# A change to a kernel

A Trainium2 kernel in Tile. Each change is traced through the code before it is run; then its result is given, and at the end why.

## The inputs

From the reference program:

~~~python
D_MODEL = 1024
BATCH = 1
SEQ = 256
DEPTH = 2
N_MIXERS = 2
N_RET_LAYERS = (DEPTH + 1) // 2
N_MLA_LAYERS = DEPTH // 2
MIX_WIDTH = D_MODEL
MEM_LEN = 256
MEM_HEADS = 4
MEM_HEAD_DIM = 64
MEM_WIDTH = MEM_HEADS * MEM_HEAD_DIM
TOK_WIDTH = MIX_WIDTH - MEM_WIDTH
RET_HEADS = 6
RET_DK = 128
RET_DV = TOK_WIDTH // RET_HEADS
RET_CHUNK = 128
RET_IN = 4 * TOK_WIDTH + MEM_WIDTH
MLA_HEADS = 6
MLA_NOPE = 64
MLA_ROPE = 32
MLA_DV = TOK_WIDTH // MLA_HEADS
MLA_Q_RANK = 256
MLA_KV_RANK = 128
MLA_IN = MLA_Q_RANK + MLA_KV_RANK + MLA_ROPE + MEM_WIDTH
MLA_SCALE = (MLA_NOPE + MLA_ROPE) ** -0.5
Q_BLOCK = 128
D_FF = 2816
FFN_RES_WEIGHT = 0.5
ROPE_THETA = 10000.0
NORM_EPS = 1e-6
MIX_WIDTH_2 = D_MODEL
ATTN_HEADS = 8
ATTN_HEAD_DIM = 64
ATTN_DIM = ATTN_HEADS * ATTN_HEAD_DIM
CONV_DIM = D_MODEL // 4
CONV_WIDTH = 3
POOL_WINDOWS = (2, 4, 8, 16)
N_POOL_GROUPS = len(POOL_WINDOWS)
POOL_DIM = D_MODEL // 4
POOL_GD = POOL_DIM // N_POOL_GROUPS
RMS_EPS = 1e-6
def setup_inputs(seed=0):
    out = dict(first_inputs(seed))
    for name, value in second_inputs(seed + 1).items():
        if name != "x":
            out[name + "_2"] = value
    return out
def setup_inputs(seed=0):
    import zlib
    import numpy as np
    out = dict(_drawn_inputs(seed))
    spreads = {}
    factors = {'mem_norm': 6.028,
     'ret_head_norm': 7.554,
     'mla_q_norm': 4.536,
     'mla_kv_norm': 3.075,
     'pool_scale_2': 3.431}
    for name, (base, spread) in spreads.items():
        noise = np.random.default_rng([zlib.crc32(name.encode()), seed]).standard_normal(out[name].shape)
        drawn = base * np.exp(spread * noise) if base else spread * noise
        out[name] = __import__('jax').numpy.asarray(drawn.astype(out[name].dtype))
    for name, factor in factors.items():
        out[name] = (out[name] * factor).astype(out[name].dtype)
    return out
~~~

## The kernel

This version passes the check below. Parts that the changes do not touch are left out, as marked.

~~~python
import math
from contextlib import ExitStack
import concourse.bass as bass
import concourse.tile as tile
from concourse import mybir
from concourse.masks import make_identity
from concourse._compat import with_exitstack
F32 = mybir.dt.float32
F32R = mybir.dt.float32r
BF16 = mybir.dt.bfloat16
I32 = mybir.dt.int32
AF = mybir.ActivationFunctionType
# ... lines 13 to 15 left out
P = 128
D = 1024
KD = 8
S = 256
FF = 2816
NJ = FF // 256
EPS = 1e-6
NEG = -1.0e30
CH = 2048
# ... lines 25 to 31 stand in the diff
M2_ORDER = (3, 2, 0, 1)
@with_exitstack
def tile_kernel(ctx: ExitStack, tc: tile.TileContext, a: dict, out: bass.AP):
    nc = tc.nc
    V, A, G, TE = nc.vector, nc.scalar, nc.gpsimd, nc.tensor
    const = ctx.enter_context(tc.tile_pool(name="const", bufs=1))
    wraw = ctx.enter_context(tc.tile_pool(name="wraw", bufs=RAW))
    wsp = ctx.enter_context(tc.tile_pool(name="wsp", bufs=RING))
    st = ctx.enter_context(tc.tile_pool(name="st", bufs=6))
    txp = ctx.enter_context(tc.tile_pool(name="txp", bufs=2))
    psG = ctx.enter_context(tc.tile_pool(name="psG", bufs=2, space=PSUM))
    psT = ctx.enter_context(tc.tile_pool(name="psT", bufs=2, space=PSUM))
    psA = ctx.enter_context(tc.tile_pool(name="psA", bufs=1, space=PSUM))
    def f32(ap):
        return ap.bitcast(F32)
# ... lines 47 to 49 left out
    def add(key, parts, held=False):
        plan.append((key, parts, held))
    def plan_rows(key, w, lo, n, k0, nk, held=False):
        add(key, [((nk, n), 0, kpn(w)[:, k0:k0 + nk, lo:lo + n])], held)
# ... lines 54 to 56 left out
    def plan_gu(b, l, f, j):
        for hf in range(2):
            ks = slice(4 * hf, 4 * hf + 4)
            cs = slice(256 * j, 256 * j + 256)
# ... lines 61 to 69 left out
    def plan_dn(b, l, f, j, held=False):
# ... lines 71 to 87 left out
    def plan_ret():
        w = a["ret_w_in"][0]
        def blocks(name, lo):
            for hf in range(2):
                plan_rows(("ret", name, 0, hf), w, lo, 512, 4 * hf, 4)
            plan_rows(("ret", name, 1, 0), w, lo + 512, 256, 0, 8)
# ... lines 94 to 96 left out
        plan_rows(("ret", "qm"), w, 3072, 256, 0, 8)
        blocks("v", 1536)
        blocks("g", 2304)
        plan_out("ret_o", a["w_o"][0], RET_ORDER)
    def plan_mla():
        w = a["mla_w_in"][0]
# ... lines 103 to 112 stand in the diff
        for hf in range(2):
            plan_rows(("m2", "v", hf), w, 1024, 512, 4 * hf, 4)
        for name, lo in (("q0", 0), ("k0", 512), ("q1", 256), ("k1", 768),
                         ("p", 2304), ("c", 1792), ("h", 2048), ("b", 1536)):
            plan_rows(("m2", name), w, lo, 256, 0, 8)
# ... lines 118 to 131 left out
    ring, held = [], []
# ... lines 133 to 144 left out
        t = wraw.tile([P, CH], F32, tag="raw", name="raw")
        n = chunk_cols(i)
        for dims, pos, src in plan[i][1]:
# ... lines 148 to 156 left out
    def emit_unit():
# ... lines 158 to 166 left out
            split_t[i] = (where.tile([P, CH], F32R, tag="hi", name="hi", bufs=bufs),
                          where.tile([P, CH], F32R, tag="lo", name="lo", bufs=bufs))
        hi, lo = split_t[i]
# ... lines 170 to 172 left out
        cs = slice(c0, c1)
        A.copy(hi[:, cs], r[:, cs])
        V.tensor_tensor(out=lo[:, cs], in0=r[:, cs], in1=f32(hi[:, cs]), op=ALU.subtract)
# ... lines 176 to 184 left out
    def pump(units):
        cols = 1024 * units
        while cols > 0 and (cur["col"] or may_start()):
            emit_unit()
            cols -= cur["unit"]
    class Chunk:
        def __init__(self, key):
            i = cur["take"]
            assert plan[i][0] == key, (plan[i][0], key)
            cur["take"] += 1
            while cur["split"] <= i:
                assert cur["col"] or may_start(), key
                emit_unit()
            self.i, self.key = i, key
            self.hi, self.lo = split_t.pop(i)
            self.n = self.hi.shape[1]
        def free(self):
            released.add(self.i)
    def tform(po, xh, xl, k, t, ch, kk, cols, start, stop):
        ts = slice(P * t, P * t + P)
        if len(ch.hi.shape) == 4:
            wh = ch.hi[:, kk].rearrange("p s b -> p (s b)")
            wl = ch.lo[:, kk].rearrange("p s b -> p (s b)")
        else:
            wh, wl = ch.hi[:, kk, cols], ch.lo[:, kk, cols]
# ... lines 210 to 221 stand in the diff
        cs = slice(P * m, P * m + P)
        for k in range(KD):
            TE.matmul(po, lhsT=ch.hi[:, k, cs], rhs=xh[:, k, :], start=k == 0, stop=False)
            TE.matmul(po, lhsT=ch.hi[:, k, cs], rhs=xl[:, k, :], start=False, stop=False)
            TE.matmul(po, lhsT=ch.lo[:, k, cs], rhs=xh[:, k, :], start=False, stop=k == KD - 1)
    def out_part(acc, lh, ll, ch, k0, t, start, stop):
        ts = slice(P * t, P * t + P)
        cols = [slice(512 * n, 512 * n + 512) for n in range(2)]
        groups = [(n,) for n in range(2)] if stop else [(0, 1)]
        for ns in groups:
            for kk in range(ch.n):
# ... lines 233 to 237 left out
                for n in ns:
                    TE.matmul(acc[:, n, :], lhsT=lw, rhs=ch.hi[:, kk, cols[n]], start=False, stop=s1)
    def acc_tile(t):
        return psA.tile([P, 2, 512], F32, tag=f"acc{t}", name=f"acc{t}")
    def g_tile():
        return psG.tile([P, 512], F32, tag="g", name="g")
    def t_tile():
        return psT.tile([P, 512], F32, tag="tr", name="tr")
    def transpose(o, i):
        TE.transpose(o, i, ident[0:i.shape[0], 0:i.shape[0]])
    def split_to(hi, lo, src):
# ... lines 249 to 256 stand in the diff
    mhalf = const.tile([P, 8], F32, name="mhalf")
    gT = const.tile([P, KD, 25], F32, name="gT")
    sT = const.tile([P, 2, 16], F32, name="sT")
    cosr = const.tile([P, 2, 64], F32, name="cosr")
    sinr = const.tile([P, 2, 64], F32, name="sinr")
    cosm = const.tile([P, 2, 16], F32, name="cosm")
    sinm = const.tile([P, 2, 16], F32, name="sinm")
# ... lines 264 to 274 stand in the diff
        A.activation(junk, src, AF.Square, scale=1.0 / 32.0, accum_out=ms)
        return rsq(ms, name)
    def tx(t, src, gcol, xh, xl):
        ts = slice(P * t, P * t + P)
        for g in range(2):
            tr = t_tile()
            for i in range(4):
                k = 4 * g + i
                transpose(tr[:, P * i:P * i + P], src[:, P * k:P * k + P])
            tmp = txp.tile([P, 4, P], F32, tag="txtmp", name="txtmp", bufs=2)
            V.tensor_tensor(
                out=tmp, in0=tr.rearrange("p (k n) -> p k n", k=4),
                in1=gT[:, 4 * g:4 * g + 4, gcol:gcol + 1].to_broadcast([P, 4, P]), op=ALU.mult)
            split_to(xh[:, 4 * g:4 * g + 4, ts], xl[:, 4 * g:4 * g + 4, ts], tmp)
    def next_x(gcol):
        def fn(t):
# ... lines 291 to 296 stand in the diff
    def post(t, acc, weight, last=False):
        sc = math.sqrt(1.0 / (D * weight * weight))
        ms = st.tile([P, 2], F32, tag="ms2", name="ms2")
        m1 = st.tile([P, 1], F32, tag="m1", name="m1")
        r = st.tile([P, 1], F32, tag="rpost", name="rpost")
        fg = txp.tile([P, D], F32, tag="fg", name="fg", bufs=2)
        cols = [slice(512 * n, 512 * n + 512) for n in range(2)]
        for n in range(2):
            A.activation(junk[:, cols[n]], acc[:, n, :], AF.Square, scale=sc, accum_out=ms[:, n:n + 1])
            if n == 1:
                V.scalar_tensor_tensor(out=m1, in0=ms[:, 0:1], scalar=EPS / (weight * weight), in1=ms[:, 1:2],
# ... lines 308 to 317 left out
    def turn(src, nk, *dsts):
        n = src.shape[0]
        tr = t_tile()
        for k in range(nk):
            transpose(tr[:, n * k:n * k + n], src[:, P * k:P * k + P])
        tr = tr[:, 0:n * nk].rearrange("p (k r) -> p k r", k=nk)
        for dst, ks, rs in dsts:
# ... lines 325 to 328 left out
        A.dma_start(out=rows[0][0:12, :], in_=a["norm_g_2"].rearrange("l r d -> (l r) d"))
        for r0, n, src in ((CONV, 256, a["conv_w_2"].rearrange("l w c -> (l w) c")), (PSC, 256, a["pool_scale_2"]),
                           (QN, 256, a["mla_q_norm"]), (KVN, 128, a["mla_kv_norm"]),
                           (HN, 128, a["ret_head_norm"].rearrange("o h d -> (o h) d")),
                           (NS, D, a["mem_norm"].rearrange("(o d) -> o d", o=1))):
            A.dma_start(out=rows[1][r0:r0 + src.shape[0], 0:n], in_=src)
    def rest_of_rows():
        turn(rows[0][0:12, :], KD, (gT[:, :, 12:24], slice(0, KD), slice(0, 12)))
        turn(rows[1][0:NS + 1, :], KD, (sT, slice(0, 2), slice(0, NS)), (gT[:, :, 24:25], slice(0, KD), slice(NS, NS + 1)))
    with tc.tile_pool(name="pool0", bufs=1) as pool0:
# ... lines 339 to 341 left out
        A.dma_start(out=row, in_=a["norm_gains"].rearrange("l r d -> (l r) d"))
        emit_dma()
        nc.sync.dma_start(out=xs[1], in_=a["x"][0, P:S, :])
        emit_dma()
        V.memset(warm, 0.0)
# ... lines 347 to 352 stand in the diff
    def rope_tables(pool):
        A.dma_start(out=lgd, in_=a["ret_log_decay"].rearrange("o w h -> (o w h)").partition_broadcast(P))
        posi = pool.tile([P, 2], I32, name="posi", bufs=1)
        for t in range(2):
            A.dma_start(out=posi[:, t:t + 1], in_=a["positions"][0:1, P * t:P * t + P].rearrange("o p -> p o"))
        posf = pool.tile([P, 2], F32, name="posf", bufs=1)
        invf = pool.tile([P, 80], F32, name="invf", bufs=1)
        for i in range(64):
            G.memset(invf[:, i:i + 1], 1.0 / (10000.0 ** (2 * i / 128)))
# ... lines 362 to 369 stand in the diff
            magic = 12582912.0
            V.tensor_scalar(kk_, ang, 1.0 / TWO_PI, None, op0=ALU.mult)
            V.tensor_scalar(kk_, kk_, magic, None, op0=ALU.add)
            V.tensor_scalar(kk_, kk_, magic, None, op0=ALU.subtract)
            rem, parts = TWO_PI, []
            for _ in range(3):
                e = math.floor(math.log2(rem))
                c = math.floor(rem / 2.0 ** (e - 7)) * 2.0 ** (e - 7)
                parts.append(c)
                rem -= c
            parts.append(rem)
# ... lines 381 to 388 left out
            A.activation(sinm, ang[:, :, 64:80], AF.Sin)
            A.activation(cosr, kk_[:, :, 0:64], AF.Sin)
            A.activation(cosm, kk_[:, :, 64:80], AF.Sin)
        return rest
    def ffn(b, l, f, tx1, nxt, last=False, extra=None):
        row = 6 * l + (1 if f == 0 else 5)
        key = (b, l, f)
        with tc.tile_pool(name="ffn", bufs=2) as pool:
            cur["held"] = pool
            held.clear()
            load_pgain(row, b)
# ... lines 400 to 435 stand in the diff
                if j not in dc:
                    dc[j] = Chunk(("dn",) + key + (j,))
                if acc[t] is None:
                    acc[t] = acc_tile(t)
                out_part(acc[t], ah[j], al[j], dc[j], 0, t, j == 0, j == NJ - 1)
                if t == 1:
# ... lines 442 to 465 stand in the diff
                    load_rows()
# ... lines 467 to 481 stand in the diff
            dn(NJ - 3, 1, 0)
            dn(NJ - 2, 1, 0)
            if not last:
                nxt(0)
            dn(NJ - 1, 1, 0)
            post(1, acc[1], 0.5, last)
            cur["held"] = None
    def out_proj(key, mixh, mixl, order, nxt, before=None, fill=None):
        acc = [acc_tile(t) for t in range(2)]
        ch = [Chunk((key, order[0]))]
# ... lines 492 to 502 left out
        for i in range(1, 4):
            if i == 3:
                nxt(0)
                pump(4)
            out_part(acc[1], mixh, mixl, ch[i], 2 * order[i], 1, False, i == 3)
            ch[i].free()
        post(1, acc[1], 1.0)
        pump(4)
    class Memory:
        def __init__(self, l, pool, ep):
# ... lines 513 to 534 stand in the diff
        def kblk(self, m):
            if m == 0:
                self.c = Chunk(("mem", self.l, "k"))
                self.po = g_tile()
            block_s(self.po[:, S * m:S * m + S], self.c, m, self.h, self.lo)
            if m == 1:
                self.c.free()
                A.copy(self.kT, self.po.rearrange("p (m s) -> p m s", m=2))
    class MemAttn:
        def __init__(self, mem, qmT, scale, pool, tag, bufs, mixh, mixl):
            self.mem, self.qmT, self.scale, self.pool, self.tag, self.bufs = mem, qmT, scale, pool, tag, bufs
            self.mix = (mixh, mixl)
            self.p, self.pT = {}, {}
        def s(self, t):
            po = acc_tile(t)
            for pr in range(2):
                for e in range(2):
                    rs = slice(64 * e, 64 * e + 64)
                    TE.matmul(po[:, e, S * pr:S * pr + S], lhsT=self.qmT[rs, pr, P * t:P * t + P],
                              rhs=self.mem.kT[rs, pr, :], start=True, stop=True)
            nm = st.tile([P, 4], F32, tag="nm", name="nm")
            V.tensor_reduce(out=nm, in_=po.rearrange("p e (r s) -> p (e r) s", r=2), axis=AX.X, op=ALU.max)
            sc = self.scale[t]
            sm = st.tile([P, 4], F32, tag="sm", name="sm")
            if sc is None:
                V.tensor_scalar(nm, nm, -0.125, None, op0=ALU.mult)
                sc = 0.125
            else:
                V.tensor_scalar(nm, nm, sc, -1.0, op0=ALU.mult, op1=ALU.mult)
            p = self.pool.tile([P, 4, S], F32, tag=self.tag, name="mp", bufs=self.bufs)
            for h in range(4):
                A.activation(p[:, h, :], po[:, h // 2, S * (h % 2):S * (h % 2) + S], AF.Exp,
                             bias=nm[:, h:h + 1], scale=sc, accum_out=sm[:, h:h + 1])
            V.reciprocal(sm, sm)
            for h in range(4):
                V.tensor_scalar(p[:, h, :], p[:, h, :], sm[:, h:h + 1], None, op0=ALU.mult)
            self.p[t] = p
        def tr(self, t):
            p = self.p.pop(t)
            pT = self.pool.tile([P, 2, 4, P], F32, tag=self.tag, name="mpT", bufs=self.bufs)
            for m in range(2):
                q = t_tile()
                for h in range(4):
                    transpose(q[:, P * h:P * h + P], p[:, h, P * m:P * m + P])
                A.copy(pT[:, m], q.rearrange("p (h n) -> p h n", h=4))
            self.pT[t] = pT
        def o(self, t):
            pT = self.pT.pop(t)
            po = t_tile()
            for h in range(4):
                e, pr = h // 2, h % 2
                for m in range(2):
                    TE.matmul(po[64 * e:64 * e + 64, P * pr:P * pr + P],
                              lhsT=self.mem.v[:, m, P * pr + 64 * e:P * pr + 64 * e + 64],
                              rhs=pT[:, m, h, :], start=m == 0, stop=m == 1)
            ts = slice(P * t, P * t + P)
            split_to(self.mix[0][:, 6:8, ts], self.mix[1][:, 6:8, ts],
                     po[:, 0:2 * P].rearrange("p (k n) -> p k n", k=2))
    def retention(tx1, nxt):
        with tc.tile_pool(name="ret", bufs=1) as pool, ExitStack() as late:
# ... lines 595 to 601 left out
            qmT = pool.tile([P, 2, S], F32, name="qmT")
# ... lines 603 to 605 left out
            ep = early.enter_context(tc.tile_pool(name="ret_e", bufs=1))
            mem = Memory(0, pool, ep)
# ... lines 608 to 623 left out
            chunks, pos = {}, {}
# ... lines 625 to 640 left out
            def ev(name, b, t):
                po = pos.pop((name, b, t))
                nh, h0 = NH[b], H0[b]
                cs = slice(P * h0, P * h0 + P * nh)
                if name in "qk":
# ... lines 646 to 653 left out
                    G.tensor_tensor(out=qr[:, :, 0:64], in0=tcs[:, :, 0:64], in1=tsn[:, :, 64:128], op=ALU.subtract)
                    G.tensor_tensor(out=qr[:, :, 64:128], in0=tcs[:, :, 64:128], in1=tsn[:, :, 0:64], op=ALU.add)
                    def fin():
                        tr = t_tile()
                        for i in range(nh):
                            transpose(tr[:, P * i:P * i + P], qr[:, i, :])
                        dst = qT if name == "q" else kT
                        A.copy(dst[:, h0:h0 + nh, P * t:P * t + P],
                               tr[:, 0:P * nh].rearrange("p (h n) -> p h n", h=nh))
                    rope_q.append(fin)
                elif name == "v":
# ... lines 665 to 674 stand in the diff
            def sct(h):
                po = t_tile()
                for jt in range(2):
                    TE.matmul(po[:, S * jt:S * jt + S], lhsT=kT[:, h, P * jt:P * jt + P], rhs=qT[:, h, :],
                              start=True, stop=True)
                w = lp.tile([P, 2, S], F32, tag="sc", name="sc", bufs=6)
                d = dec.pop(h).rearrange("p b n -> p (b n)")
# ... lines 682 to 709 left out
            def ttok(t):
                for g in range(2):
                    tr = t_tile()
# ... lines 713 to 758 left out
            lp = late.enter_context(tc.tile_pool(name="ret_l", bufs=1))
            vt = [lp.tile([P, 768], F32, name=f"vt{t}") for t in range(2)]
            gs = [lp.tile([P, 768], F32, name=f"gs{t}") for t in range(2)]
# ... lines 762 to 773 left out
            ma = MemAttn(mem, qmT, rs8, pool, W4, NW4, None, None)
# ... lines 775 to 788 left out
            ma.tr(1)
            sct(4)
            sct(5)
            mixhl = pool.tile([P, 2, KD, S], F32R, tag="big", name="mixhl")
            mixh, mixl = mixhl[:, 0], mixhl[:, 1]
            mx["h"], mx["l"] = mixh, mixl
            ma.mix = (mixh, mixl)
            blk("g", 0, 0)
            ma.o(0)
            blk("g", 1, 0)
# ... lines 799 to 809 stand in the diff
            load_pgain(9, 0)
            early = ExitStack()
            qmT = pool.tile([P, 2, S], F32, name="qmT")
            qkT = pool.tile([P, 12, S], F32, name="qkT")
            qT, kT = qkT[0:96, 0:6], qkT[0:96, 6:12]
# ... lines 815 to 829 stand in the diff
            def cev(t):
                c = ep.tile([P, 416], F32, tag="c", name="c", bufs=2)
                A.activation(c, gps.pop("c"), AF.Copy, scale=rinv[t][:, 0:1])
                cs_[t] = c
                ms = st.tile([P, 2], F32, tag="msc", name="msc")
                A.activation(junk[:, 0:256], c[:, 0:256], AF.Square, scale=1.0 / 16.0, accum_out=ms[:, 0:1])
                A.activation(junk[:, 256:384], c[:, 256:384], AF.Square, scale=P ** -0.5, accum_out=ms[:, 1:2])
                r = rsq(ms, "rc")
# ... lines 838 to 848 left out
            def tcq(t):
                ts = slice(P * t, P * t + P)
                tr = t_tile()
# ... lines 852 to 859 left out
            def tqm(t):
                tr = t_tile()
# ... lines 862 to 865 left out
            def up(t):
# ... lines 867 to 878 left out
                for n in range(3):
                    o = akv[:, n, 0:384] if n < 2 else gkv[:, 0:384]
                    w = cu[1]
                    cs = slice(384 * n, 384 * n + 384)
# ... lines 883 to 922 left out
            def tqk(t):
                for src, dst in ((qf[t], qT), (kf[t], kT)):
                    for g in range(2):
                        tr = t_tile()
# ... lines 927 to 959 left out
            def so(t, hp):
                x = pT.pop((t, hp))
                po = t_tile()
                for e in range(2):
                    for m in range(2):
                        TE.matmul(po[:, P * e:P * e + P], lhsT=vt[m][:, 2 * hp + e, :], rhs=x[:, e, m, :],
                                  start=m == 0, stop=m == 1)
                ts = slice(P * t, P * t + P)
                split_to(mixh[:, 2 * hp:2 * hp + 2, ts], mixl[:, 2 * hp:2 * hp + 2, ts],
                         po[:, 0:2 * P].rearrange("p (k n) -> p k n", k=2))
            mem.load(0)
            mem.load(1)
            cmm(0)
            tx1()
# ... lines 974 to 982 stand in the diff
            qmblk(1)
# ... lines 984 to 1022 stand in the diff
            ch = {}
            def o_(i, t):
                c = MLA_ORDER[i]
                if i not in ch:
                    ch[i] = Chunk(("mla_o", c))
                out_part(acc[t], mixh, mixl, ch[i], 2 * c, t, i == 0, i == 3)
                if t == 1:
                    ch[i].free()
# ... lines 1031 to 1047 left out
            pump(3)
            o_(3, 1)
            post(1, acc[1], 1.0)
            pump(4)
    def mixer2(l, tx1, nxt):
        with tc.tile_pool(name="mix2", bufs=1) as pool:
            load_pgain(6 * l + 3, 1)
            qT = pool.tile([P, 4, S], F32, name="qT")
            kT = pool.tile([P, 4, S], F32, name="kT")
# ... lines 1057 to 1076 stand in the diff
                    G.affine_select(out=msk[:, c0:c0 + P], in_=msk[:, c0:c0 + P], compare_op=ALU.is_gt, fill=NEG,
                                    base=0, pattern=[[1, P]], channel_multiplier=-1)
                G.memset(bd, 0.0)
                for buf in (pad, s_a, s_b):
# ... lines 1081 to 1094 stand in the diff
                if not vc:
                    vc.extend(Chunk(("m2", "v", hf)) for hf in range(2))
                po = g_tile()
                block_t(po, t, vc)
                if t == 1:
                    for c in vc:
                        c.free()
                return po
            def vev(t, po):
                A.activation(vt[t], po, AF.Copy, scale=rinv[t][:, 0:1])
            def q0blk(t):
                if not qc:
                    qc.append(Chunk(("m2", "q0")))
                po = g_tile()[:, 0:256]
                block_t(po, t, qc)
                if t == 1:
                    qc[0].free()
                qsb[t] = pool.tile([P, 256], F32, tag="z", name="q0", bufs=3)
                V.tensor_scalar(qsb[t], po, rinv[t][:, 0:1], None, op0=ALU.mult)
            def tq0():
                tr = t_tile()
                for m in range(2):
# ... lines 1117 to 1130 stand in the diff
                c = Chunk(("m2", name))
                po = g_tile()
                for m in range(2):
                    block_s(po[:, S * m:S * m + S], c, m, xTh, xTl)
                c.free()
                return po.rearrange("p (m s) -> p m s", m=2)
            def scaled(name, dst, r=None):
                V.tensor_tensor(out=dst, in0=sblk(name), in1=bcn(rb if r is None else r), op=ALU.mult)
            zs, ls = {}, {}
            def zstep(i):
                po = acc_tile(i % 2)
                for e in range(2):
                    rs = slice(64 * e, 64 * e + 64)
                    TE.matmul(po[:, e, 0:256], lhsT=kT[rs, i, 0:P], rhs=qT[rs, i, :], start=True, stop=True)
                for e in range(2):
                    rs = slice(64 * e, 64 * e + 64)
# ... lines 1147 to 1168 stand in the diff
                z = zs.pop(i)
                po = t_tile()[:, 0:S]
                for e in range(2):
                    o = po[64 * e:64 * e + 64, :]
                    hs = slice(128 * i + 64 * e, 128 * i + 64 * e + 64)
# ... lines 1174 to 1179 stand in the diff
                G.tensor_tensor(out=s_b[:, 1, 2:f], in0=s_a[:, 1, 2:f], in1=s_a[:, 1, 0:f - 2], op=ALU.add)
                G.tensor_tensor(out=s_b[hi_, 0, 2:f], in0=s_a[hi_, 0, 2:f], in1=s_a[hi_, 0, 0:f - 2], op=ALU.add)
                G.tensor_copy(s_a[hi_, 0, :], s_b[hi_, 0, :])
                G.tensor_tensor(out=s_a[:, 1, 4:f], in0=s_b[:, 1, 4:f], in1=s_b[:, 1, 0:f - 4], op=ALU.add)
                G.tensor_tensor(out=s_b[hi_, 1, 8:f], in0=s_a[hi_, 1, 8:f], in1=s_a[hi_, 1, 0:f - 8], op=ALU.add)
                G.tensor_copy(s_a[hi_, 1, 16:f], s_b[hi_, 1, 16:f])
                G.tensor_tensor(out=s_a[:, :, 16:f], in0=s_a[:, :, 16:f], in1=rcnt, op=ALU.mult)
                G.tensor_tensor(out=s_a[:, :, 16:f], in0=s_a[:, :, 16:f], in1=pad[:, :, 16:f], op=ALU.subtract)
            def pool_maps():
                po = t_tile()
                for m in range(2):
                    TE.matmul(po[:, S * m:S * m + S], lhsT=bd[:, m, :], rhs=s_a[:, m, 16:f], start=True, stop=True)
                for m in range(2):
                    ps = sT[:, m, PSC + l:PSC + l + 1]
                    A.activation(mixh[:, 6 + m, :], po[:, S * m:S * m + S], AF.Copy, scale=ps)
                    V.scalar_tensor_tensor(out=mixl[:, 6 + m, :], in0=po[:, S * m:S * m + S], scalar=ps,
                                           in1=f32(mixh[:, 6 + m, :]), op0=ALU.mult, op1=ALU.subtract)
# ... lines 1197 to 1213 stand in the diff
            zstep(1)
# ... lines 1215 to 1237 stand in the diff
            for m in range(2):
                V.tensor_scalar(y[:, m, :], u[:, m, :], sT[:, m, cw + 2:cw + 3], None, op0=ALU.mult)
                for d in (1, 2):
                    V.scalar_tensor_tensor(out=y[:, m, d:S], in0=u[:, m, 0:S - d],
                                           scalar=sT[:, m, cw + 2 - d:cw + 3 - d], in1=y[:, m, d:S],
                                           op0=ALU.mult, op1=ALU.add)
            G.tensor_tensor(out=y, in0=y, in1=bcn(rb), op=ALU.mult)
# ... lines 1245 to 1247 left out
            split_to(mixh[:, 4:6, :], mixl[:, 4:6, :], u)
# ... lines 1249 to 1254 left out
    ffn(0, 0, 0, second(next_x(0)), n_, extra=rope_tables)
# ... lines 1256 to 1297 left out
~~~

## The check

Each version is built for the chip and then run in the instruction-level simulator with its race detector on. The run must end, and the outputs must be finite and agree with the reference within bounds. A version can fail by a data race, a semaphore race, a deadlock, NaN or inf, wrong values, a read of memory that it has not written, or a refusal by the build. The simulator fills memory that was never written with NaN and refuses most reads of bytes that still belong to an earlier tile. Tile gives a tile its slot at its first write; tiles of one tag take their slots in the order in which the code first writes them, while other ready work may be reordered; a deadlock over slots is found when the kernel is built.

## Change 1, to the kernel above

~~~diff
--- before.py
+++ after.py
@@ -25,7 +25,7 @@
 RING = 4
 RAW = 3
 HELD = 3
-UNIT = 1024
+NA = 3
 TWO_PI = 2.0 * math.pi
 RET_ORDER = (3, 0, 1, 2)
 MLA_ORDER = (3, 0, 1, 2)
@@ -103,10 +103,10 @@
         for hf in range(2):
             plan_rows(("mla", "c", hf), w, 0, 416, 4 * hf, 4)
         plan_rows(("mla", "qm"), w, 416, 256, 0, 8)
-        plan_rows(("mem", 1, "v"), a["mem_w_kv"][1], 256, 256, 0, 8)
+        plan_rows(("mem", 1, "k"), a["mem_w_kv"][1], 0, 256, 0, 8)
         plan_rows(("mla", "uq"), a["mla_w_uq"][0], 0, 576, 0, 2)
         plan_rows(("mla", "ukv"), a["mla_w_ukv"][0], 0, 1152, 0, 1)
-        plan_rows(("mem", 1, "k"), a["mem_w_kv"][1], 0, 256, 0, 8)
+        plan_rows(("mem", 1, "v"), a["mem_w_kv"][1], 256, 256, 0, 8)
         plan_out("mla_o", a["w_o"][1], MLA_ORDER)
     def plan_mix2(l):
         w = a["w_in_2"][l]
@@ -210,12 +210,14 @@
         TE.matmul(po, lhsT=xh[:, k, ts], rhs=wh, start=start, stop=False)
         TE.matmul(po, lhsT=xh[:, k, ts], rhs=wl, start=False, stop=False)
         TE.matmul(po, lhsT=xl[:, k, ts], rhs=wh, start=False, stop=stop)
-    def block_t(po, t, chunks, cols=slice(None), xh=None, xl=None):
+    def block_t(po, t, chunks, cols=slice(None), xh=None, xl=None, mid=None, at=3):
         xh, xl = (xTh, xTl) if xh is None else (xh, xl)
         n = sum(c.n for c in chunks)
         k = 0
         for c in chunks:
             for kk in range(c.n):
+                if mid and k == at:
+                    mid()
                 tform(po, xh, xl, k, t, c, kk, cols, k == 0, k == n - 1)
                 k += 1
     def block_s(po, ch, m, xh, xl):
@@ -249,8 +251,9 @@
         A.copy(hi, src)
         V.tensor_tensor(out=lo, in0=src, in1=f32(hi), op=ALU.subtract)
     xs = [const.tile([P, D], F32, name=f"x{t}") for t in range(2)]
-    xTh = const.tile([P, KD, S], F32R, name="xTh")
-    xTl = const.tile([P, KD, S], F32R, name="xTl")
+    xT = const.tile([P, KD, 2, S], F32R, name="xT")
+    xTh, xTl = xT[:, :, 0, :], xT[:, :, 1, :]
+    ones = const.tile([P, P], F32R, name="ones")
     junk = const.tile([P, D], BF16, name="junk")
     ident = const.tile([P, P], F32, name="ident")
     pgain = const.tile([P, D], F32, name="pgain")
@@ -264,11 +267,12 @@
     lgd = const.tile([P, 12], F32, name="lgd")
     CONV, PSC, QN, KVN, HN = 0, 6, 8, 9, 10
     rinv = [None, None]
+    rsq_at = [None]
     def rsq(ms, name):
         n = ms.shape[1]
         r = st.tile([P, 8], F32, tag="rsq", name=name, bufs=8)
         V.tensor_scalar(ms, ms, EPS, None, op0=ALU.add)
-        G.tensor_tensor(out=r[:, 0:n], in0=ms, in1=mhalf[:, 0:n], op=ALU.pow)
+        rsq_at[0] = G.tensor_tensor(out=r[:, 0:n], in0=ms, in1=mhalf[:, 0:n], op=ALU.pow)
         return r
     def x_stats(src, name="rinv"):
         ms = st.tile([P, 1], F32, tag="ms", name="ms")
@@ -291,6 +295,15 @@
             tx(t, xs[t], gcol, xTh, xTl)
             rinv[t] = x_stats(xs[t])
         return fn
+    def token_norms(pool):
+        po = t_tile()
+        rb = pool.tile([P, S], F32, tag="rb", name="rb", bufs=1)
+        for t in range(2):
+            dg = pool.tile([P, P], F32, tag="dg", name="dg", bufs=1)
+            V.tensor_scalar(dg, ident, rinv[t][:, 0:1], None, op0=ALU.mult)
+            TE.matmul(po[:, P * t:P * t + P], lhsT=f32(ones), rhs=dg, start=True, stop=True)
+        A.copy(rb, po[:, 0:S])
+        return rb
     def load_pgain(row, b):
         src = a["norm_gains" if b == 0 else "norm_g_2"].rearrange("l r d -> (l r) d")
         nc.sync.dma_start(out=pgain, in_=src[row, :].partition_broadcast(P))
@@ -347,6 +360,7 @@
         A.activation(warm, warm, AF.Silu)
         make_identity(nc, ident)
         G.memset(mhalf, -0.5)
+        G.memset(f32(ones), 1.0)
         with tc.high_priority():
             turn(row, KD, (gT[:, :, 0:12], slice(0, KD), slice(0, 12)))
             next_x(0)(0)
@@ -362,8 +376,8 @@
         for i in range(16):
             G.memset(invf[:, 64 + i:65 + i], 1.0 / (10000.0 ** (2 * i / 32)))
         def rest():
-            ang = pool.tile([P, 2, 80], F32, tag="sg", name="ang")
-            kk_ = pool.tile([P, 2, 80], F32, tag="sg", name="kk_")
+            ang = pool.tile([P, 2, 80], F32, tag="g", name="ang")
+            kk_ = pool.tile([P, 2, 80], F32, tag="g", name="kk_")
             V.tensor_copy(posf, posi)
             for t in range(2):
                 V.tensor_scalar(ang[:, t, :], invf, posf[:, t:t + 1], None, op0=ALU.mult)
@@ -400,36 +414,67 @@
             ah, al, av = {}, {}, {}
             gc, gp = {}, {}
             more = extra(pool) if extra else None
-            def gu_mm(j, t):
+            def gu_mm(j, t, mid=None):
                 if j not in gc:
                     gc[j] = [Chunk(("gu",) + key + (j, hf)) for hf in range(2)]
                 gp[j, t] = g_tile()
-                block_t(gp[j, t], t, gc[j])
+                block_t(gp[j, t], t, gc[j], mid=mid)
                 if t == 1:
                     for c in gc.pop(j):
                         c.free()
             def gu_ev(j, t):
                 po = gp.pop((j, t))
-                sg = pool.tile([P, 256], F32, tag="sg", name="sg")
+                if t == 0:
+                    av[j] = pool.tile([P, 2, S], F32, tag="v", name="av")
+                sg = pool.tile([P, 256], F32, tag="g", name="sg")
                 A.activation(sg, po[:, 0:256], AF.Silu, scale=rinv[t][:, 0:1])
-                v = pool.tile([P, 256], F32, tag="av", name="av", bufs=5)
-                V.scalar_tensor_tensor(out=v, in0=po[:, 256:512], scalar=rinv[t][:, 0:1], in1=sg,
+                V.scalar_tensor_tensor(out=av[j][:, t], in0=po[:, 256:512], scalar=rinv[t][:, 0:1], in1=sg,
                                        op0=ALU.mult, op1=ALU.mult)
-                av[j, t] = v
             def gu(j, t, units=3):
                 gu_mm(j, t)
                 gu_ev(j, t)
                 pump(units)
+            def parts(j, src):
+                ah[j] = pool.tile([P, 2, S], F32R, tag="ah", name="ah", bufs=NA)
+                al[j] = pool.tile([P, 2, S], F32R, tag="al", name="al", bufs=NA)
+                split_to(ah[j], al[j], src)
             def tr(j):
-                ah[j] = pool.tile([P, 2, S], F32R, tag="ah", name="ah", bufs=4)
-                al[j] = pool.tile([P, 2, S], F32R, tag="al", name="al", bufs=4)
+                v = av.pop(j)
                 p = t_tile()
                 for kk in range(2):
                     for t in range(2):
-                        transpose(p[:, S * kk + P * t:S * kk + P * t + P],
-                                  av[j, t][:, P * kk:P * kk + P])
-                split_to(ah[j], al[j], p.rearrange("p (k s) -> p k s", k=2))
-                del av[j, 0], av[j, 1]
+                        transpose(p[:, S * kk + P * t:S * kk + P * t + P], v[:, t, P * kk:P * kk + P])
+                parts(j, p.rearrange("p (k s) -> p k s", k=2))
+            def block(j, s, m):
+                po = (g_tile if s == 0 else t_tile)()
+                cs = slice(P * m, P * m + P)
+                for k in range(KD):
+                    c, kk = gc[j][k // 4], k % 4
+                    TE.matmul(po, lhsT=c.hi[:, kk, s, cs], rhs=xT[:, k].rearrange("p a n -> p (a n)"),
+                              start=k == 0, stop=False)
+                    TE.matmul(po[:, 0:S], lhsT=c.lo[:, kk, s, cs], rhs=xTh[:, k, :], start=False, stop=k == KD - 1)
+                return po
+            def gs(j, units=2):
+                gc[j] = [Chunk(("gu",) + key + (j, hf)) for hf in range(2)]
+                g = pool.tile([P, 2, S], F32, tag="g", name="g")
+                v = pool.tile([P, 2, S], F32, tag="v", name="v")
+                for m in range(2):
+                    po = block(j, 0, m)
+                    A.copy(g[:, m], po[:, S:2 * S])
+                    V.tensor_tensor(out=g[:, m], in0=po[:, 0:S], in1=g[:, m], op=ALU.add)
+                    V.tensor_tensor(out=g[:, m], in0=g[:, m], in1=rb, op=ALU.mult)
+                    A.activation(g[:, m], g[:, m], AF.Silu)
+                    G.tensor_tensor(out=g[:, m], in0=g[:, m], in1=rb, op=ALU.mult)
+                    pump(units)
+                    po = block(j, 1, m)
+                    A.copy(v[:, m], po[:, S:2 * S])
+                    V.tensor_tensor(out=v[:, m], in0=po[:, 0:S], in1=v[:, m], op=ALU.add)
+                    V.tensor_tensor(out=v[:, m], in0=v[:, m], in1=g[:, m], op=ALU.mult)
+                    if m == 1:
+                        for c in gc.pop(j):
+                            c.free()
+                    pump(units)
+                parts(j, v)
             acc = [None, None]
             dc = {}
             def dn(j, t, units=2):
@@ -442,24 +487,21 @@
                     dc.pop(j).free()
                 pump(units)
             gu_mm(0, 0)
-            if tx1:
-                tx1()
             gu_ev(0, 0)
-            gu(1, 0, 0)
+            gu_mm(1, 0, tx1)
+            gu_ev(1, 0)
             cur["unit"] = 1024
             gu(0, 1)
             gu(1, 1)
-            gu(2, 0)
+            rb = token_norms(pool)
+            gs(2)
             tr(0)
             tr(1)
-            gu(2, 1)
             for j in range(2):
                 dn(j, 0)
                 dn(j, 1)
             for j in range(3, NJ - 2):
-                gu(j, 0)
-                tr(j - 1)
-                gu(j, 1)
+                gs(j)
                 dn(j - 1, 0)
                 dn(j - 1, 1)
                 if more and j == 3:
@@ -467,15 +509,10 @@
                 if more and j == 4:
                     more()
                     rest_of_rows()
-            gu(NJ - 2, 0)
-            tr(NJ - 3)
-            gu(NJ - 2, 1)
+            gs(NJ - 2)
             cur["unit"] = 512
-            gu(NJ - 1, 0)
-            tr(NJ - 2)
-            gu(NJ - 1, 1, 4)
+            gs(NJ - 1)
             dn(NJ - 3, 0, 2)
-            tr(NJ - 1)
             dn(NJ - 2, 0, 2)
             dn(NJ - 1, 0, 0)
             post(0, acc[0], 0.5, last)
@@ -513,22 +550,22 @@
             self.l, self.ep = l, ep
             self.kT = pool.tile([P, 2, S], F32, name="mkT")
             self.v = pool.tile([P, 2, S], F32, name="mv")
-            self.h = ep.tile([P, KD, S], F32R, name="memTh")
-            self.lo = ep.tile([P, KD, S], F32R, name="memTl")
+            self.h = ep.tile([P, KD, S], F32R, tag="mixh", name="memTh")
+            self.lo = ep.tile([P, KD, S], F32R, tag="mixl", name="memTl")
             self.m = [None, None]
         def load(self, t):
             self.m[t] = txp.tile([P, D], F32, tag="fg", name="mem", bufs=2)
-            A.dma_start(out=self.m[t], in_=a["mem"][0, P * t:P * t + P, :])
+            (nc.sync if self.l == 0 else A).dma_start(out=self.m[t], in_=a["mem"][0, P * t:P * t + P, :])
         def norm(self, t):
             r = x_stats(self.m[t], "rmem")
             V.tensor_scalar(self.m[t], self.m[t], r[:, 0:1], None, op0=ALU.mult)
         def tx(self, t):
             tx(t, self.m[t], 24, self.h, self.lo)
-        def vblk(self, t):
+        def vblk(self, t, mid=None):
             if t == 0:
                 self.c = Chunk(("mem", self.l, "v"))
                 self.po = g_tile()
-            block_t(self.po[:, S * t:S * t + S], t, [self.c], xh=self.h, xl=self.lo)
+            block_t(self.po[:, S * t:S * t + S], t, [self.c], xh=self.h, xl=self.lo, mid=mid, at=6)
             if t == 1:
                 self.c.free()
                 A.copy(self.v, self.po.rearrange("p (m s) -> p m s", m=2))
@@ -665,10 +702,10 @@
                     A.activation(vt[t][:, cs], po, AF.Copy, scale=rinv[t][:, 0:1])
                 else:
                     A.activation(gs[t][:, cs], po, AF.Silu, scale=rinv[t][:, 0:1])
-            def blk(name, b, t):
+            def blk(name, b, t, units=4):
                 mm(name, b, t)
                 ev(name, b, t)
-                pump(4)
+                pump(units)
             def fin1():
                 rope_q.pop(0)()
             sc_ = {}
@@ -799,11 +836,13 @@
             yv(0)
             ma.o(1)
             ln(0)
-            blk("g", 0, 1)
+            blk("g", 0, 1, 0)
             yv(1)
-            blk("g", 1, 1)
+            blk("g", 1, 1, 0)
             ttok(0)
+            pump(2)
             ln(1)
+            pump(2)
             out_proj("ret_o", mixh, mixl, RET_ORDER, nxt, lambda t: t == 1 and ttok(1))
     def mla(tx1, nxt):
         with tc.tile_pool(name="mla", bufs=1) as pool, ExitStack() as late:
@@ -815,15 +854,15 @@
             vt = [pool.tile([P, 6, P], F32, name=f"vt{t}") for t in range(2)]
             ep = early.enter_context(tc.tile_pool(name="mla_e", bufs=1))
             cT = ep.tile([P, 2, 3, S], F32R, name="cT")
-            mem = Memory(1, pool, ep)
+            mem = Memory(1, pool, pool)
             cqm, cc, cu = [], [], []
             cs_, rq, rkv, qms = [None] * 2, [None] * 2, [None] * 2, [None] * 2
             gps = {}
-            def cmm(t):
+            def cmm(t, mid=None):
                 if not cc:
                     cc.extend(Chunk(("mla", "c", hf)) for hf in range(2))
                 gps["c"] = g_tile()[:, 0:416]
-                block_t(gps["c"], t, cc)
+                block_t(gps["c"], t, cc, mid=mid, at=6)
                 if t == 1:
                     for c in cc:
                         c.free()
@@ -974,9 +1013,8 @@
             cev(0)
             qmblk(0)
             mem.norm(0)
-            mem.tx(0)
             key_rope(0)
-            cmm(1)
+            cmm(1, lambda: mem.tx(0))
             cev(1)
             tcq(0)
             mem.norm(1)
@@ -984,39 +1022,40 @@
             key_rope(1)
             tqm(0)
             mem.tx(1)
-            mem.vblk(0)
             tcq(1)
+            mem.kblk(0)
             up(0)
-            mem.vblk(1)
             tqm(1)
             pump(4)
-            mem.kblk(0)
+            mem.kblk(1)
             up(1)
             tqk(0)
-            mem.kblk(1)
             pump(4)
             tqk(1)
             early.close()
             lp = late.enter_context(tc.tile_pool(name="mla_l", bufs=1))
-            mixh = lp.tile([P, KD, S], F32R, name="mixh")
-            mixl = lp.tile([P, KD, S], F32R, name="mixl")
-            ma = MemAttn(mem, qmT, [None, None], lp, "m4", 3, mixh, mixl)
+            ma = MemAttn(mem, qmT, [None, None], lp, "m4", 4, None, None)
             ma.s(0)
             s_(0, 0)
+            ma.s(1)
+            mem.vblk(0)
             s_(0, 1)
-            ma.s(1)
             ma.tr(0)
+            mixh = pool.tile([P, KD, S], F32R, tag="mixh", name="mixh")
+            mixl = pool.tile([P, KD, S], F32R, tag="mixl", name="mixl")
+            ma.mix = (mixh, mixl)
+            mem.vblk(1)
             st_(0, 0)
             s_(0, 2)
+            ma.tr(1)
+            ma.o(0)
             so(0, 0)
-            ma.o(0)
             st_(0, 1)
             s_(1, 0)
-            ma.tr(1)
+            ma.o(1)
             so(0, 1)
             st_(0, 2)
             s_(1, 1)
-            ma.o(1)
             so(0, 2)
             pump(4)
             acc = [acc_tile(t) for t in range(2)]
@@ -1057,20 +1096,17 @@
             vt = [pool.tile([P, 512], F32, name=f"vt{t}") for t in range(2)]
             mixh = pool.tile([P, KD, S], F32R, name="mixh")
             mixl = pool.tile([P, KD, S], F32R, name="mixl")
-            tri = pool.tile([P, P], F32, name="tri")
-            ones = pool.tile([P, P], F32, name="ones")
+            tri = pool.tile([P, P], F32R, name="tri")
             msk = pool.tile([P, 384], F32, name="msk")
             rcnt = pool.tile([P, 2, S], F32, name="rcnt")
             bd = pool.tile([P, 2, P], F32, name="bd")
             pad = pool.tile([P, 2, 16 + S], F32, name="pad")
             s_a = pool.tile([P, 2, 16 + S], F32, name="s_a")
             s_b = pool.tile([P, 2, 16 + S], F32, name="s_b")
-            rb = pool.tile([P, S], F32, name="rb")
             rb2 = pool.tile([P, S], F32, name="rb2")
             f = 16 + S
             def fixed():
-                G.memset(ones, 1.0)
-                G.affine_select(out=tri, in_=ones, compare_op=ALU.is_ge, fill=0.0, base=0,
+                G.affine_select(out=tri, in_=f32(ones), compare_op=ALU.is_ge, fill=0.0, base=0,
                                 pattern=[[-1, P]], channel_multiplier=1)
                 G.memset(msk, 0.0)
                 for c0 in (0, 256):
@@ -1081,14 +1117,12 @@
                     G.memset(buf[:, :, 0:16], 0.0)
                 for g in range(4):
                     rs = slice(64 * (g % 2), 64 * (g % 2) + 64)
-                    G.iota(rcnt[rs, g // 2, :], [[1, S]], base=1, channel_multiplier=0,
+                    G.memset(rcnt[rs, g // 2, 16:S], 0.5 ** (g + 1))
+                    G.iota(rcnt[rs, g // 2, 0:16], [[1, 16]], base=1, channel_multiplier=0,
                            allow_small_or_imprecise_dtypes=True)
-                    A.dma_start(out=bd[rs, g // 2, rs], in_=a["pool_w_2"][l, g])
-            def counts():
-                for g in range(4):
-                    rs = slice(64 * (g % 2), 64 * (g % 2) + 64)
-                    V.tensor_scalar(rcnt[rs, g // 2, :], rcnt[rs, g // 2, :], float(2 ** (g + 1)), None, op0=ALU.min)
-                V.reciprocal(rcnt, rcnt)
+                    G.tensor_scalar(rcnt[rs, g // 2, 0:16], rcnt[rs, g // 2, 0:16], float(2 ** (g + 1)), None,
+                                    op0=ALU.min)
+                    nc.sync.dma_start(out=bd[rs, g // 2, rs], in_=a["pool_w_2"][l, g])
             vc, qc = [], []
             qsb = [None, None]
             def vblk(t):
@@ -1117,14 +1151,6 @@
                     for t in range(2):
                         transpose(tr[:, S * m + P * t:S * m + P * t + P], qsb[t][:, P * m:P * m + P])
                 A.copy(qT[:, 0:2], tr.rearrange("p (m s) -> p m s", m=2))
-            def norms():
-                po = t_tile()
-                for t in range(2):
-                    dg = pool.tile([P, P], F32, tag="dg", name="dg", bufs=1)
-                    V.tensor_scalar(dg, ident, rinv[t][:, 0:1], None, op0=ALU.mult)
-                    TE.matmul(po[:, P * t:P * t + P], lhsT=ones, rhs=dg, start=True, stop=True)
-                A.copy(rb, po[:, 0:S])
-                G.tensor_tensor(out=rb2, in0=rb, in1=rb, op=ALU.mult)
             def bcn(r):
                 return r.unsqueeze(1).to_broadcast([P, 2, S])
             def sblk(name):
@@ -1147,22 +1173,29 @@
                     TE.matmul(po[:, e, 256:384], lhsT=kT[rs, i, P:2 * P], rhs=qT[rs, i, P:2 * P],
                               start=True, stop=True)
                 z = pool.tile([P, 2, 384], F32, tag="z", name="z", bufs=3)
-                w = pool.tile([P, 2, 384], F32, tag="w", name="w", bufs=3)
+                w = pool.tile([P, 2, 384], F32, tag="w", name="w", bufs=2)
                 V.scalar_tensor_tensor(out=z, in0=po[:, :, 0:384], scalar=0.125,
                                        in1=msk.unsqueeze(1).to_broadcast([P, 2, 384]), op0=ALU.mult, op1=ALU.add)
                 V.scalar_tensor_tensor(out=w, in0=z, scalar=-1.0, in1=z, op0=ALU.mult, op1=ALU.min)
                 A.activation(w, w, AF.Exp)
                 A.activation(w, w, AF.Ln, bias=1.0)
-                V.scalar_tensor_tensor(out=w, in0=z, scalar=0.0, in1=w, op0=ALU.max, op1=ALU.add)
                 zs[i], ls[i] = z, w
             def cstep(i):
                 z, w = zs.pop(i), ls.pop(i)
-                for e in range(2):
-                    po = t_tile()
-                    TE.matmul(po[:, 0:256], lhsT=tri, rhs=w[:, e, 0:256], start=True, stop=False)
-                    TE.matmul(po[:, 128:256], lhsT=ones, rhs=w[:, e, 256:384], start=False, stop=True)
-                    TE.matmul(po[:, 256:384], lhsT=tri, rhs=w[:, e, 256:384], start=True, stop=True)
-                    V.tensor_tensor(out=z[:, e, :], in0=z[:, e, :], in1=po[:, 0:384], op=ALU.subtract)
+                V.scalar_tensor_tensor(out=w, in0=z, scalar=0.0, in1=w, op0=ALU.max, op1=ALU.add)
+                wp = [pool.tile([P, 2, 384], F32R, tag=f"w{j}", name="wp", bufs=2 - j) for j in range(2)]
+                split_to(wp[0], wp[1], w)
+                ac = acc_tile(i % 2)
+                p0 = ac[:, 0, :].rearrange("p (e n) -> p e n", e=2)
+                p1 = ac[:, 1, 0:256].rearrange("p (e n) -> p e n", e=2)
+                for j in range(2):
+                    TE.matmul(p0, lhsT=tri, rhs=wp[j][:, :, 0:256], start=j == 0, stop=False)
+                for j in range(2):
+                    TE.matmul(p0[:, :, 128:256], lhsT=ones, rhs=wp[j][:, :, 256:384], start=False, stop=j == 1)
+                for j in range(2):
+                    TE.matmul(p1, lhsT=tri, rhs=wp[j][:, :, 256:384], start=j == 0, stop=j == 1)
+                V.tensor_tensor(out=z[:, :, 0:256], in0=z[:, :, 0:256], in1=p0, op=ALU.subtract)
+                V.tensor_tensor(out=z[:, :, 256:384], in0=z[:, :, 256:384], in1=p1, op=ALU.subtract)
                 A.activation(z, z, AF.Exp)
                 zs[i] = z
             def ostep(i):
@@ -1174,6 +1207,8 @@
                     TE.matmul(o, lhsT=vt[0][:, hs], rhs=z[:, e, 0:256], start=True, stop=False)
                     TE.matmul(o[:, P:S], lhsT=vt[1][:, hs], rhs=z[:, e, 256:384], start=False, stop=True)
                 split_to(mixh[:, i, :], mixl[:, i, :], po)
+            def counts():
+                V.reciprocal(rcnt[:, :, 0:16], rcnt[:, :, 0:16])
             def windows():
                 hi_ = slice(64, 128)
                 G.tensor_tensor(out=s_a[:, :, 1:f], in0=pad[:, :, 1:f], in1=pad[:, :, 0:f - 1], op=ALU.add)
@@ -1197,17 +1232,19 @@
             v0 = vblk(0)
             tx1()
             vev(0, v0)
-            fixed()
+            with tc.issue_after(rsq_at[0].ins):
+                fixed()
             q0blk(0)
             vev(1, vblk(1))
             pump(3)
             q0blk(1)
-            counts()
-            norms()
+            rb = token_norms(pool)
+            G.tensor_tensor(out=rb2, in0=rb, in1=rb, op=ALU.mult)
             pump(3)
             scaled("k0", kT[:, 0:2])
             tq0()
             pump(4)
+            tc.keep_in_program_order(A.preload_act_table_set("natural_log_exp_and_others"))
             zstep(0)
             scaled("q1", qT[:, 2:4])
             pump(4)
@@ -1215,23 +1252,24 @@
             scaled("k1", kT[:, 2:4])
             cstep(0)
             pump(4)
-            zstep(2)
+            counts()
             scaled("p", pad[:, :, 16:])
             windows()
+            zstep(2)
+            ostep(0)
             cstep(1)
-            ostep(0)
             pump(4)
-            zstep(3)
             gc = pool.tile([P, 2, S], F32, name="gc")
             scaled("c", gc, rb2)
+            zstep(3)
+            ostep(1)
             cstep(2)
-            ostep(1)
             pump(4)
             u = pool.tile([P, 2, S], F32, name="u")
             hv = sblk("h")
             V.tensor_tensor(out=u, in0=hv, in1=gc, op=ALU.mult)
+            ostep(2)
             cstep(3)
-            ostep(2)
             pump(4)
             y = gc
             cw = CONV + 3 * l
~~~

### Trace

1. The diff, hunk by hunk.
 - Constants: `UNIT` is replaced by `NA = 3`.
 - `plan_mla`: the mem "k" and "v" chunks swap places.
 - `block_t`: gains a `mid` callback at step `at`.
 - Const pool: `xTh`, `xTl` become views of one `xT [P, KD, 2, S]`; new `ones [P, P]` F32R.
 - `rsq`: stores its Pool instruction in `rsq_at`.
 - `token_norms(pool)`: one `tr` PSUM tile, tags `rb` and `dg`, bufs=1.
 - Start-up: memset of `f32(ones)`.
 - `rope_tables.rest`: tag `sg` becomes `g`.
 - `ffn`: `av[j]` becomes one `[P, 2, S]` tile of tag `v`; `sg` takes tag `g`; `ah`/`al` drop from 4 to 3 buffers; new `block` and `gs`; the order of calls changes.
 - `Memory`: tags `mixh`, `mixl`; load queue; `mid` in `vblk`.
 - `retention`: different pump counts.
 - `mla`: memory tiles live in `pool`, `mixh`/`mixl` share their tags, `m4` has 4 buffers, k before v.
 - `mixer2`: split `cstep` in F32R, shorter `rcnt`, `issue_after`, a table preload, reordered steps.

2. `block_t` with `mid`: `mid()` runs between two matmuls of one accumulation group. `gu_mm(1, 0, tx1)` has 8 k-steps, so `tx1` is emitted before k=3. Could its transposes clear the group's bits? They write `t_tile()` in `psT`, while the group lies in `psG`, and two live tiles never share a bank. The k-loop for t=0 reads only columns 0:128 of `xTh`, and `tx1` writes columns 128:256. Closed.

3. `xT` views: `block` uses `xT[:, k].rearrange("p a n -> p (a n)")` as a 512-column moving operand, hi then lo, which are contiguous. Output is 512 fp32, one bank. The first matmul starts the whole bank; the second adds the `c.lo` product to columns 0:256, whose bits were set by the first. Columns 256:512 then hold hi*xl and are added by `A.copy` plus `V.tensor_tensor`. Each `V` instruction has one PSUM input. The sum is hi*xh + lo*xh + hi*xl, as `tform` gives. Closed.

4. `ffn` slots. The pool is `tc.tile_pool(name="ffn", bufs=2)`, and tag `v` gives no `bufs`, so it has 2 slots. The calls in order are `gu_mm(0, 0)`, `gu_ev(0, 0)`, `gu_mm(1, 0, tx1)`, `gu_ev(1, 0)`, `gu(0, 1)`, `gu(1, 1)`, `rb = token_norms(pool)`, `gs(2)`, `tr(0)`, `tr(1)`.
 - `gu_ev(0, 0)` first writes `av[0]`: slot 1 of `v`.
 - `gu_ev(1, 0)` first writes `av[1]`: slot 2 of `v`.
 - `gu(0, 1)` and `gu(1, 1)` fill the second halves and allocate nothing of that tag.
 - The only readers of `av[0]` and `av[1]` are the transposes in `tr(0)` and `tr(1)`: `transpose(p[...], v[:, t, P * kk:P * kk + P])`. Both slots stay taken until those run.
 - `gs(2)` makes a third tile, `v = pool.tile([P, 2, S], F32, tag="v", name="v")`, first written by `A.copy(v[:, m], po[:, S:2 * S])` at m=0. It needs `av[0]`'s slot or `av[1]`'s.

5. Can the scheduler avoid a stall by running `tr(0)` ahead of that copy? The transposes need only `av[0]`, already complete, and their output `p = t_tile()`. Tag `tr` in `psT` has 2 buffers, so the order of first writes in that tag matters:
 - `token_norms`: its `po` is read by `A.copy(rb, po[:, 0:S])`; nothing blocks that, so its slot returns.
 - `gs(2)`, m=0: `block(2, 1, 0)` uses `t_tile`, because `(g_tile if s == 0 else t_tile)()` with s=1. Call this T1.
 - `gs(2)`, m=1: `block(2, 1, 1)` uses a second one, T2.
 - `tr(0)`: `p` is T3.
 Tiles of one tag are first written in code order, so T3 follows T1 and T2. With two slots T3 needs T1 or T2 released.

6. When is T1 released? Its accessors are the matmuls, `A.copy(v[:, m], po[:, S:2 * S])` and `V.tensor_tensor(out=v[:, m], in0=po[:, 0:S], in1=v[:, m], op=ALU.add)`. The copy needs a slot of tag `v`; the add needs the copy's result. T2 is read only by the same pair at m=1, into the same unplaced `v`. So:
 - `v` of `gs(2)` waits for `av[0]` (or `av[1]`) to be released.
 - `av[0]` waits for the `tr(0)` transposes, `av[1]` for those of `tr(1)`.
 - Those write T3 and T4, which wait for T1 or T2.
 - T1 and T2 wait for `v` of `gs(2)`.
 The cycle is closed. Reordering ready work does not help, since each member lacks a slot and none is ready.

7. Is there another way out? `av.pop(j)` in Python does not release a slot; a release waits for the accessors of the tile. `tx1`'s and `token_norms`' tiles are earlier and only free slots that T1 and T2 then take. The `g` tag is not involved: both `sg` tiles are read once and returned. In the old code `av` had 5 buffers of `[P, 256]`: `gu(2, 0)` came after four, took the fifth, and `tr(0)`, `tr(1)` came before `gu(2, 1)`. There the count fitted; here three tiles are wanted from two slots before the first reader. Later trips, `gs(3)` onward, hold one `v` at a time, since `parts(j, v)` reads it at the end of `gs`, so the cycle is only at `gs(2)`. It is met in the first `ffn` call.

8. `ah`/`al` with 3 buffers: `gs(2)` emits `parts(2)` first, then `tr(0)`, `tr(1)`: three tiles. `gs(3)` needs a fourth after `dn(0, ...)` and `dn(1, ...)`, which are emitted before it. At the tail, `parts(NJ - 1)` is the third with NJ-3 and NJ-2. Closed.

9. `mla`: the takes are c, qm, k, then `up`'s chunks, then v, as the new plan lists them. `memTh`/`memTl` are last read in `vblk(1)`; `mixh`/`mixl` are first written by `ma.o(0)`, later in code, so the shared slot frees in order. `m4`: two `p` and two `pT`, four slots. Closed; the bodies of `s_` and `st_` are left out.

10. `mixer2`: `cstep(i)` writes `p0`, one bank of the acc tile, and `p1` in the other. `p0` starts over all columns, and the `ones` product then adds to `[:, :, 128:256]`. `w0` has 2 buffers and `w1` 1, each read by its own step's matmuls. `tri` is written by `affine_select`, `ones` by the start-up memset, before use. The Trainium skill does not say whether a value set through an fp32 view may feed an F32R matmul; the verdict does not need it.

11. Weighing: the slot cycle of steps 4 to 6 holds on every schedule, in the first `ffn`, through tag `v` (2 slots) and tag `tr` (2 slots). Nothing else checked fails. The forecast is a deadlock over tile slots, found when the kernel is built.

Verdict before the run: it deadlocks (chance of passing: 4 in 100).

### Result

The version deadlocked.

~~~text
DeadlockException: Deadlock detected!
Tile v_467 (needed by I-515, InstTensorCopy from kernel.py::470) is waiting for a slot of tag 'v' (without tag= or offset=, a tile's tag is its name) of pool 'ffn' (bufs=2); all of that tag's slots are held by av_294, av_371.
Tile tr_573 (needed by I-574, InstMatmult from kernel.py::249) is waiting for a slot of tag 'tr' (without tag= or offset=, a tile's tag is its name) of pool 'psT' (bufs=2); all of that tag's slots are held by tr_498, tr_540.
Tile hi_626 (needed by I-628, InstTensorCopy from kernel.py::174) is waiting for a slot of tag 'hi' (without tag= or offset=, a tile's tag is its name) of pool 'wsp' (bufs=4); all of that tag's slots are held by hi_448, hi_490, hi_560, hi_604.
Tile raw_632 (needed by I-633, InstDMACopy from kernel.py::149) is waiting for a slot of tag 'raw' (without tag= or offset=, a tile's tag is its name) of pool 'wraw' (bufs=3); all of that tag's slots are held by raw_496, raw_566, raw_610.
If the tiles on a line above must be live at the same time, raise bufs= for their tag or give some of them another tag.
  line 1332, in kernel: with _tile.TileContext(nc) as tc:
~~~

## Trying a fix

Steps 4 to 6 found this cycle: `v_467` waits for `av_294` and `av_371`, whose reader writes `tr_573`, which waits for `tr_498` and `tr_540`. The order of calls is the fault; emitting both transposes before `gs(2)` cures it without another buffer.

~~~diff
--- before.py
+++ after.py
@@ -495,7 +495,7 @@
             gu(1, 1)
             rb = token_norms(pool)
-            gs(2)
             tr(0)
             tr(1)
+            gs(2)
             for j in range(2):
                 dn(j, 0)
~~~

The `tr` tiles of both transposes now precede those of `gs(2)`, so both `av` slots come free first. `parts` is still called three times before `dn(0, 0)`, which fits `NA = 3`; chunk order and pool sizes stay. The blocked `hi` and `raw` tiles are likely only downstream. Left-out bodies in `mla`, and `ones` filled through an fp32 view for F32R matmuls, could hide a second fault, but the odds favour a pass. Chance of passing: 77 in 100.

The patched version passed the check.

The run confirms that the new order removes the slot cycle and that no second fault stops the check; the patched version was not run on a chip. It cures the fault and keeps every hunk, giving up only the emission of `gs(2)`'s matmuls ahead of the transposes. A third buffer for tag `v`, in `gs` and `gu_ev`, would be another place; no run of it is shown. "whose reader writes `tr_573`" fits one `av` tile: the other's reader writes the next `tr` tile.

## Why change 1 failed

The deciding rule is the check's: tiles of one tag are first written in code order, so the transposes' `tr` tiles cannot overtake the two block tiles of `gs(2)`, even when their own inputs are ready. Before the change, the fifth `av` buffer let `gu(2, 0)` be evacuated while four tiles waited, and both transposes came before another was needed.

On a chip. The build stops while the instructions are being ordered, so no program exists and nothing reaches a chip.

The trace in hindsight. The forecast was right, by the real cause: steps 4 to 6 set out the ring that the message prints on its `v` and `tr` lines.

Step 7 has a false detail: "both `sg` tiles are read once" should be four, since `gu_ev` runs for (0, 0), (1, 0), (0, 1) and (1, 1) before `gs(2)`; its conclusion that tag `g` is not involved stands. Step 1's "shorter `rcnt`" fits only the columns that `G.iota` and the reciprocal cover; the tile keeps its shape `[P, 2, S]`.

Step 2's "`tx1` writes columns 128:256" rests on `second`, whose body is left out, and step 9 leaves `s_` and `st_` open.

The patched version keeps every other line, so step 10's doubt over F32R `ones` set through an fp32 view is settled for the build and simulator only.

To carry over. When calls are reordered, tiles change tag or a tag's `bufs` is lowered, list the first writes of each tag in code order and ask which accessors must still run before any held slot comes free. If for every held slot one of these waits, directly or through other tags, on the very write that lacks a slot, the build deadlocks.
